# A change to a kernel

A Trainium2 kernel in Tile. Each change is traced through the code before it is run; then its result is given, and at the end why.

## The inputs

From the reference program:

~~~python
D_MODEL = 1024
BATCH = 1
SEQ = 512
DEPTH = 1
CHUNK = 64
N_META = 16
Q_BLOCK = 128
A_HEADS = 8
A_KV_HEADS = 2
A_HEAD_DIM = 64
IDX_HEADS = 8
IDX_DIM = 32
TOPK_MAX = 256
A_Q = A_HEADS * A_HEAD_DIM
A_KV = A_KV_HEADS * A_HEAD_DIM
IDX_Q = IDX_HEADS * IDX_DIM
A_COLS = A_Q + 2 * A_KV + IDX_Q + IDX_DIM + IDX_HEADS
R_HEADS = 8
R_HEAD_DIM = 64
R_WIDTH = R_HEADS * R_HEAD_DIM
W_LORA = 64
A_LORA = 64
G_LORA = 128
R_COLS = 3 * R_WIDTH + W_LORA + A_LORA + G_LORA
GN_EPS = 64e-5
GATE_COLS = 2 * D_MODEL
IN_COLS = A_COLS + R_COLS + GATE_COLS
N_EXPERTS = 16
N_GROUPS = 4
EXPERTS_PER_GROUP = N_EXPERTS // N_GROUPS
TOP_K_EXPERTS = 2
D_EXPERT = 512
LN_EPS = 1e-5
ALPHA = (2 * DEPTH) ** 0.25
BETA = (8 * DEPTH) ** -0.25
kernel_name = 'hybrid_dsa_rwkv7_grouped_moe_deepnorm'
~~~

## The kernel

This version passes the check below. Parts that the changes do not touch are left out, as marked.

~~~python
import math
from contextlib import ExitStack
import concourse.bass as bass
import concourse.tile as tile
from concourse import mybir
from concourse._compat import with_exitstack
F32 = mybir.dt.float32
F32R = mybir.dt.float32r
I32 = mybir.dt.int32
AF = mybir.ActivationFunctionType
ALU = mybir.AluOpType
AX = mybir.AxisListType
PSUM = bass.MemoryType.PSUM
DRAM = bass.MemoryType.DRAM
D = 1024
KT = 8
T = 512
NM = 16
NTOK = T + NM
HA = NM + 256
NCH = 9
LN_EPS = 1e-5
GN_EPS = 64e-5
ALPHA = 2.0 ** 0.25
# ... lines 25 to 30 stand in the diff
TOPK = 128
INADM, PICKED, NOTSEL = -1e38, -3e38, -1e30
SD = math.exp(-0.5)
CG, CMU, CW0, CA0, CKK, CKA, CRK, CGG, CGB = 0, 16, 30, 34, 38, 42, 46, 50, 54
NCOL = 58
@with_exitstack
def trunk(ctx, tc, I, out, probe=None):
    nc = tc.nc
    V, A, G, PE, SP = nc.vector, nc.scalar, nc.gpsimd, nc.tensor, nc.sync
    probe = probe or (lambda *a: None)
    const = ctx.enter_context(tc.tile_pool(name="const", bufs=1))
    ps = ctx.enter_context(tc.tile_pool(name="ps", bufs=1, space=PSUM))
    dram = ctx.enter_context(tc.tile_pool(name="dram", bufs=1, space=DRAM))
    def bank(name, tag="ps"):
        return ps.tile([128, 512], F32, name=name, tag=tag, bufs=BANKS[tag])
    jp = const.tile([128, 128], I32, name="jp")
    G.iota(jp, pattern=[[1, 128]], base=0, channel_multiplier=-1)
    ident = const.tile([128, 128], F32, name="ident")
    V.tensor_scalar(ident, jp, 0.0, None, op0=ALU.is_equal)
    tp = const.tile([128, 2, 64], I32, name="tp")
    G.iota(tp, pattern=[[0, 2], [1, 64]], base=0, channel_multiplier=-1)
    gmask = const.tile([128, 2, 64], F32, name="gmask")
    for h in range(2):
        hs = slice(h * 64, h * 64 + 64)
        V.tensor_scalar(gmask[hs, 0, :], tp[hs, 0, :], float(-64 * h), None, op0=ALU.is_ge)
        V.tensor_scalar(gmask[hs, 1, :], tp[hs, 1, :], float(-64 * h), None, op0=ALU.is_gt)
    bones = const.tile([128, 128], F32, name="bones")
    V.memset(bones, 0.0)
    V.memset(bones[0:64, 0:64], 1.0)
    V.memset(bones[64:128, 64:128], 1.0)
    rmask = const.tile([128, NCH, 64], F32, name="rmask")
    V.memset(rmask, 1.0)
    V.memset(rmask[:, :, 0:1], 0.0)
    wr = const.tile([128, KT, NE], F32, name="wr")
# ... lines 65 to 68 left out
    V.tensor_scalar(lower, jp, 0.0, None, op0=ALU.is_gt)
    dec16 = const.tile([128, NE], F32, name="dec16")
    G.iota(dec16, pattern=[[-1, NE]], base=NE, channel_multiplier=0, allow_small_or_imprecise_dtypes=True)
    tok1 = const.tile([128, 4], F32, name="tok1")
    G.iota(tok1, pattern=[[128, 4]], base=1, channel_multiplier=1, allow_small_or_imprecise_dtypes=True)
    slotr = const.tile([128, 128], F32, name="slotr")
    G.iota(slotr, pattern=[[1, 128]], base=0, channel_multiplier=0, allow_small_or_imprecise_dtypes=True)
    sdat = const.tile([128, 4, NE, 2], F32, name="sdat")
    dummy = const.tile([128, 1], F32, name="dummy")
    G.iota(dummy, pattern=[[0, 1]], base=T + 1, channel_multiplier=1, allow_small_or_imprecise_dtypes=True)
# ... lines 79 to 83 left out
    wst = ctx.enter_context(tc.tile_pool(name="wst", bufs=2))
# ... lines 85 to 91 left out
    cols = const.tile([128, NCOL], F32, name="cols")
# ... lines 93 to 99 left out
    def rstd_of(dst, var, eps, n):
        V.tensor_scalar(dst, var, eps, None, op0=ALU.add)
        G.tensor_tensor(dst, dst, nhalf[:n, 0:dst.shape[-1]], op=ALU.pow)
    def normalize(pool, x, n, eng):
        st = pool.tile([128, 2, 6], F32, name="bst", bufs=2)
        for j in range(2):
            V.bn_stats(st[:n, j, :], x[:n, j * 512:(j + 1) * 512])
        mv = pool.tile([128, 4], F32, name="bmv", bufs=2)
        V.bn_aggr(mv[:n, 0:2], st[:n])
        rstd_of(mv[:n, 2:3], mv[:n, 1:2], LN_EPS, n)
        if eng is A:
            V.scalar_tensor_tensor(mv[:n, 3:4], mv[:n, 0:1], -1.0, mv[:n, 2:3], op0=ALU.mult, op1=ALU.mult)
            A.activation(x[:n], x[:n], AF.Identity, scale=mv[:n, 2:3], bias=mv[:n, 3:4])
        else:
            V.tensor_scalar(x[:n], x[:n], mv[:n, 0:1], mv[:n, 2:3], op0=ALU.subtract, op1=ALU.mult)
    xts = {}
    for i in (0, 4, 1, 2, 3):
        xts[i] = xin.tile([128, D], F32, name="xt", bufs=5)
        SP.dma_start(xts[i][:NM if i == 4 else 128], I["meta"] if i == 4 else I["x"][i * 128:(i + 1) * 128, :])
# ... lines 119 to 121 left out
    A.dma_start(cols, I["cols"])
    for i in (0, 4, 1, 2, 3):
        n = NM if i == 4 else 128
# ... lines 125 to 127 left out
        (V if i == 4 else G).tensor_add(xt[:n], xt[:n], lnb[:n])
        if i == 4:
            p = bank("tr")
            pv = p.rearrange("p (k t) -> p k t", k=32)[:, 0:KT, :]
            for k in range(KT):
                PE.transpose(pv[:, k, :], xt[:n, k * 128:(k + 1) * 128], ident[:n, :n])
            A.activation(hthi[:, :, 0:NM], pv, AF.Copy)
            V.tensor_tensor(htlo[:, :, 0:NM], pv, hthi[:, :, 0:NM], op=ALU.subtract)
        else:
            SP.dma_start(h_dram[i * 128:(i + 1) * 128, :], xt)
            for half in range(2):
                p = bank("tr")
                pv = p.rearrange("p (k t) -> p k t", k=4)
                for k in range(4):
                    kk = half * 4 + k
                    PE.transpose(pv[:, k, :], xt[:, kk * 128:(kk + 1) * 128], ident)
                sl = (slice(None), slice(half * 4, half * 4 + 4), slice(NM + i * 128, NM + (i + 1) * 128))
                A.activation(hthi[sl], pv, AF.Copy)
                V.tensor_tensor(htlo[sl], pv, hthi[sl], op=ALU.subtract)
    acc_dram = dram.tile([T + 128, D], F32, name="acc_dram")
    zt = xin.tile([128, D], F32, name="zt", tag="xt", bufs=5)
    G.memset(zt, 0.0)
# ... lines 150 to 171 stand in the diff
        pa, pb = bank("pa", "acc"), bank("pb", "acc")
        proj(pa[:, 0:HA], hi, lo, 0, HA)
        proj(pb[:, 0:256], hi, lo, HA, NTOK)
        return pa[:, 0:HA], pb[:, 0:256]
    def proj_real(t):
        hi, lo = wtile(t)
        pa = bank("pa", "acc")
        proj(pa, hi, lo, NM, NTOK)
        return pa
    rkstack = hts.enter_context(ExitStack())
    rk = rkstack.enter_context(tc.tile_pool(name="rk", bufs=1))
    rt = rkstack.enter_context(tc.tile_pool(name="rt", bufs=1))
    omm = const.tile([128, 14], F32, name="omm")
    V.tensor_scalar(omm, cols[:, CMU:CMU + 14], -1.0, 1.0, op0=ALU.mult, op1=ALU.add)
    hcol = const.tile([128, 24], F32, name="hcol")
    V.tensor_scalar(hcol[:, 0:8], cols[:, CW0:CW0 + 8], 0.5, None, op0=ALU.mult)
    V.tensor_scalar(hcol[:, 8:12], cols[:, CKA:CKA + 4], 0.5, None, op0=ALU.mult)
    V.tensor_scalar(hcol[:, 12:16], cols[:, CKA:CKA + 4], -0.5, 1.0, op0=ALU.mult, op1=ALU.add)
    V.tensor_scalar(hcol[:, 16:20], cols[:, CKK:CKK + 4], -1.0, None, op0=ALU.mult)
    V.tensor_scalar(hcol[:, 20:24], cols[:, CKK:CKK + 4], 0.5, None, op0=ALU.mult)
    hsel = const.tile([128, 32], F32, name="hsel")
    V.memset(hsel, 0.0)
    V.memset(hsel[0:64, 0:1], 1.0)
    V.memset(hsel[64:128, 1:2], 1.0)
    waup = const.tile([128, 512], F32, name="waup")
# ... lines 197 to 296 stand in the diff
        V.scalar_tensor_tensor(bk[:, :, 0:64], sq, hcol[:, 20 + p:21 + p], e2, op0=ALU.mult, op1=ALU.mult)
# ... lines 298 to 337 stand in the diff
        for b in range(2):
            bs = slice(b * 32, b * 32 + 32)
            SP.dma_start(rho[b * Q:b * Q + Q], H.ssc.rearrange("h c t -> (h c) t")[:, bs])
            SP.dma_start(lp[b * Q:b * Q + Q], lsc[:, bs, bs])
        V.reciprocal(rho[:NQ], rho[:NQ])
        mt = rk.tile([128, 32, 32], F32, name="mt")
        G.memset(mt, 0.0)
        G.memset(mt.rearrange("p a b -> p (a b)")[:, 0:1024:33], 1.0)
        tmp = rk.tile([128, 256], F32, name="tmp")
        V.tensor_tensor(lp[:NQ], lp[:NQ], rho[:NQ].unsqueeze(2).to_broadcast([NQ, 32, 32]), op=ALU.mult)
        for s in range(31):
            n_, m_ = 31 - s, s + 1
            tv = tmp[:NQ, 0:n_ * m_].rearrange("p (a b) -> p a b", a=n_)
            V.tensor_tensor(tv, lp[:NQ, s, s + 1:32].unsqueeze(2).to_broadcast([NQ, n_, m_]),
                            mt[:NQ, s, 0:m_].unsqueeze(1).to_broadcast([NQ, n_, m_]), op=ALU.mult)
# ... lines 353 to 360 stand in the diff
        SP.dma_start(pm1[0:32], msc.rearrange("q j s -> j q s"))
        for b in range(2):
            SP.dma_start(gq[b * 32:b * 32 + 32, :, 64 + b * 32:96 + b * 32],
                         fsc[b * Q:b * Q + Q].rearrange("q s t -> s q t"))
        for q0 in range(0, Q, 16):
            m = min(16, Q - q0)
            b = bank("pmg").rearrange("p (q s) -> p q s", q=16)
            for q in range(m):
                PE.matmul(b[32:64, q, :], gq[0:32, q0 + q, 96:128], pm1[0:32, q0 + q, :], start=True, stop=True)
            A.activation(pm1[32:64, q0:q0 + m], b[32:64, 0:m], AF.Copy)
        for q0 in range(0, Q, 16):
            m = min(16, Q - q0)
            b = bank("pmh").rearrange("p (q s) -> p q s", q=16)
# ... lines 374 to 430 stand in the diff
                PE.matmul(yb[h % 2][ts, h // 2, :], rav[hs, h // 2, c, 0:64], ds[hs, h // 2, :],
# ... lines 432 to 476 stand in the diff
        proj(b[0:40, 0:t1 - t0], wihi, wilo, t0, t1, 40)
        A.activation(kw[0:40, t0:t1], b[0:40, 0:t1 - t0], AF.Copy)
    kir = sel.tile([128, NTOK], F32, name="kir")
    for r in range(4):
        A.dma_start(kir[32 * r:32 * r + 32], kw[0:32])
    wtm = sel.tile([128, 4, 8], F32, name="wtm")
    b = bank("pwi")
    for i in range(4):
        PE.transpose(b[:, 8 * i:8 * i + 8], kw[32:40, NM + i * 128:NM + i * 128 + 128], ident[32:40, 32:40])
    V.tensor_copy(wtm, b.rearrange("p (i h) -> p i h", h=8)[:, 0:4, :])
    qit = sel.tile([128, 2, T], F32, name="qit")
# ... lines 488 to 494 stand in the diff
        A.activation(qt[:, t, :], pa, AF.Copy)
    kt_ = qk.tile([128, NTOK], F32, name="kt_")
    vt = qk.tile([128, NTOK], F32, name="vt", tag="gst", bufs=2)
    for t, dst in ((20, kt_), (21, vt)):
        pa, pb = proj_all(t)
        A.activation(dst[:, 0:HA], pa, AF.Copy)
        A.activation(dst[:, HA:NTOK], pb, AF.Copy)
    vtm = qk.tile([128, 5, 128], F32, name="vtm")
    b = bank("pv")
    for j in range(4):
        PE.transpose(b[:, j * 128:(j + 1) * 128], vt[:, j * 128:(j + 1) * 128], ident)
    V.tensor_copy(vtm[:, 0:4, :], b.rearrange("p (j f) -> p j f", j=4))
# ... lines 507 to 512 stand in the diff
    biases = []
    def select(i):
        n = NM + 128 * (i + 1)
        acc = sel.tile([128, n], F32, name="acc%d" % i)
        for h in range(8):
            g, r = divmod(h, 4)
            for t0, t1 in segs(i):
                b = bank("psc", "at")
                PE.matmul(b[:, 0:t1 - t0], qit[32 * r:32 * r + 32, g, i * 128:i * 128 + 128],
                          kir[32 * r:32 * r + 32, t0:t1], start=True, stop=True)
                rl = sel.tile([128, NTOK], F32, name="rl", bufs=2)
                A.activation(rl[:, 0:t1 - t0], b[:, 0:t1 - t0], AF.Relu)
                if h == 0:
                    V.tensor_scalar(acc[:, t0:t1], rl[:, 0:t1 - t0], wtm[:, i, 0:1], None, op0=ALU.mult)
                else:
                    V.scalar_tensor_tensor(acc[:, t0:t1], rl[:, 0:t1 - t0], wtm[:, i, h:h + 1], acc[:, t0:t1],
                                           op0=ALU.mult, op1=ALU.add)
        G.memset(acc[0:64, n - 64:n], INADM)
        m8 = sel.tile([128, 8], F32, name="m8", bufs=2)
        for _ in range(TOPK // 8):
            V.max(m8, acc[:, 0:n])
            V.match_replace(acc[:, 0:n], m8, acc[:, 0:n], PICKED)
        V.tensor_scalar(acc, acc, PICKED, NOTSEL, op0=ALU.is_gt, op1=ALU.mult)
        G.memset(acc[0:64, n - 64:n], NOTSEL)
        biases.append(acc)
# ... lines 538 to 556 stand in the diff
    atstack = hts.enter_context(ExitStack())
    at = atstack.enter_context(tc.tile_pool(name="at", bufs=1, reuse_waits="tile"))
    oahi = mgp.tile([128, 4, T], F32R, name="oahi")
    oalo = mgp.tile([128, 4, T], F32R, name="oalo")
    def attend(i):
        n = NM + 128 * (i + 1)
        S = at.tile([128, 8, NTOK], F32, name="S", bufs=2)
        mx = at.tile([128, 16], F32, name="mx", bufs=2)
        sm = at.tile([128, 16], F32, name="sm", bufs=2)
        for t in range(4):
            for g in range(2):
                h = t + 4 * g
                for si, (t0, t1) in enumerate(segs(i)):
                    b = bank("psq", "at")
                    PE.matmul(b[:, 0:t1 - t0], qt[g * 64:g * 64 + 64, t, i * 128:(i + 1) * 128],
                              kt_[g * 64:g * 64 + 64, t0:t1], start=True, stop=True)
                    V.tensor_tensor_reduce(S[:, h, t0:t1], b[:, 0:t1 - t0], biases[i][:, t0:t1], 0.125,
                                           mx[:, h:h + 1] if si else -3e38, ALU.add, ALU.max, mx[:, h:h + 1])
                V.tensor_scalar(mx[:, 8 + h:9 + h], mx[:, h:h + 1], -1.0, None, op0=ALU.mult)
                A.activation(S[:, h, 0:n], S[:, h, 0:n], AF.Exp, bias=mx[:, 8 + h:9 + h], accum_out=sm[:, h:h + 1])
                V.reciprocal(sm[:, 8 + h:9 + h], sm[:, h:h + 1])
                V.tensor_scalar(S[:, h, 0:n], S[:, h, 0:n], sm[:, 8 + h:9 + h], None, op0=ALU.mult)
        o = bank("po")
        for j in range(i + 2):
            kk = 128 if j <= i else NM
            pT = at.tile([128, 8, 128], F32, name="pT", bufs=3)
            for g in range(2):
                b = bank("ppt")
                for t in range(4):
                    PE.transpose(b[0:kk, t * 128:(t + 1) * 128], S[:, 4 * g + t, j * 128:j * 128 + kk], ident)
                bv = b[0:kk].rearrange("p (h q) -> p h q", h=4)
                if g:
                    V.tensor_copy(pT[0:kk, 4:8], bv)
                else:
                    A.activation(pT[0:kk, 0:4], bv, AF.Copy)
            for g in range(2):
                PE.matmul(o[g * 64:g * 64 + 64, :], vtm[0:kk, j, g * 64:g * 64 + 64],
                          pT[0:kk, 4 * g:4 * g + 4, :], start=(j == 0), stop=(j == i + 1))
        ov = o.rearrange("p (h q) -> p h q", h=4)
        A.activation(oahi[:, :, i * 128:(i + 1) * 128], ov, AF.Copy)
        V.tensor_tensor(oalo[:, :, i * 128:(i + 1) * 128], ov, oahi[:, :, i * 128:(i + 1) * 128], op=ALU.subtract)
# ... lines 598 to 601 left out
    V.tensor_scalar(hbg, cols[:, CG:CG + 16], 0.5, None, op0=ALU.mult)
    for t in range(16):
        pa = proj_real(22 + t)
        gs_ = qk.tile([128, T], F32, name="gs_", tag="gst", bufs=2)
        c = 8 * (t % 2) + t // 2
        A.activation(gs_, pa, AF.Tanh, scale=0.5, bias=hbg[:, c:c + 1])
        SP.dma_start(g_dram[t], gs_)
# ... lines 609 to 611 left out
    A.activation(obhi, obt, AF.Copy)
    G.tensor_tensor(oblo, obt, obhi, op=ALU.subtract)
# ... lines 614 to 619 left out
    def fetch(k):
        for _ in range(k):
# ... lines 622 to 625 left out
            SP.dma_start(r, I["we"][e, c])
# ... lines 627 to 630 left out
    mthi = mtp.tile([128, KT, T], F32R, name="mthi")
    mtlo = mtp.tile([128, KT, T], F32R, name="mtlo")
    mg2s = ctx.enter_context(ExitStack())
    mg2 = mg2s.enter_context(tc.tile_pool(name="mg2", bufs=1, reuse_waits="tile"))
    for d in range(KT):
        gts = []
        for g in range(2):
            gt_ = mg2.tile([128, T], F32, name="gt%d" % g, bufs=2)
            SP.dma_start(gt_, g_dram[2 * d + g])
            gts.append(gt_)
        hi, lo = wtile(38 + d)
        ms = []
        for g, (xh, xl) in enumerate(((oahi, oalo), (obhi, oblo))):
# ... lines 644 to 650 stand in the diff
        V.scalar_tensor_tensor(mtlo[:, d, :], gts[0], 0.5, mthi[:, d, :], op0=ALU.mult, op1=ALU.subtract)
    mg2s.close()
    mgs.close()
    front = ctx.enter_context(ExitStack())
    po = front.enter_context(tc.tile_pool(name="po", bufs=1, reuse_waits="tile"))
    SP.dma_start(wr, I["w_router"])
    SP.dma_start(brt, I["b_router"].partition_broadcast(128))
    l1g, l1b = [po.tile([128, D], F32, name=n) for n in ("l1g", "l1b")]
    SP.dma_start(l1g, I["ln1_g"].partition_broadcast(128))
    SP.dma_start(l1b, I["ln1_b"].partition_broadcast(128))
    fetch(RA)
    hxs = []
    for i in range(4):
        hx = po.tile([128, D], F32, name="hx", bufs=4)
        SP.dma_start(hx, h_dram[i * 128:(i + 1) * 128, :])
        hxs.append(hx)
    x1_dram = dram.tile([T, D], F32, name="x1_dram")
    def route(i, hx):
        normalize(po, hx, 128, A)
        V.tensor_mul(hx, hx, l1g)
        (V if i == 3 else G).tensor_add(hx, hx, l1b)
        SP.dma_start(x1_dram[i * 128:(i + 1) * 128, :], hx)
        ax = wst.tile([128, D], F32, name="ax", tag="wraw", bufs=3)
        A.activation(ax, hx, AF.Copy, scale=ALPHA)
        SP.dma_start(acc_dram[i * 128:(i + 1) * 128, :], ax)
        probe("x1%d" % i, hx)
        xt_ = po.tile([128, KT, 128], F32, name="x1t", bufs=1)
        for hh in range(2):
            b = bank("pxt")
            for k in range(4):
                PE.transpose(b[:, k * 128:(k + 1) * 128], hx[:, (hh * 4 + k) * 128:(hh * 4 + k + 1) * 128], ident)
            A.activation(xt_[:, hh * 4:hh * 4 + 4, :], b.rearrange("p (k t) -> p k t", k=4), AF.Copy)
        b = bank("plg")
        for k in range(KT):
            PE.matmul(b[:, 0:NE], xt_[:, k, :], wr[:, k, :], start=(k == 0), stop=(k == KT - 1))
# ... lines 686 to 688 left out
        V.tensor_tensor(sl.rearrange("p g j -> p (g j)"), s, brt, op=ALU.add)
# ... lines 690 to 709 left out
        V.tensor_tensor(sm, s, mk, op=ALU.mult)
# ... lines 711 to 728 left out
    for u in range(8):
        r = wst.tile([128, D], F32, name="wraw", bufs=3)
        SP.dma_start(r, I["w_t"][46 + u])
        hi = po.tile([128, 2, 512], F32R, name="woh", bufs=5)
        lo = po.tile([128, 2, 512], F32R, name="wol", bufs=5)
        rv = r.rearrange("p (k f) -> p k f", k=2)
        A.activation(hi, rv, AF.Copy)
        V.tensor_tensor(lo, rv, hi, op=ALU.subtract)
        wos.append((hi, lo))
        if u == 3 or u == 7:
            hh = u // 4
            cs_ = slice(hh * 512, hh * 512 + 512)
            for i in range(4):
                b = bank("pmx", "acc")
                for k in range(KT):
                    hi, lo = wos[4 * hh + k // 2]
                    for j, (x, w) in enumerate(((mthi, hi), (mthi, lo), (mtlo, hi))):
                        PE.matmul(b, x[:, k, i * 128:(i + 1) * 128], w[:, k % 2, :],
                                  start=(k == 0 and j == 0), stop=(k == KT - 1 and j == 2))
                V.scalar_tensor_tensor(hxs[i][:, cs_], hxs[i][:, cs_], ALPHA, b, op0=ALU.mult, op1=ALU.add)
                if hh:
                    route(i, hxs[i])
    probe("sdat", sdat.rearrange("p i e c -> p (i e c)"))
# ... lines 752 to 754 left out
    me = moe.enter_context(tc.tile_pool(name="me", bufs=2, reuse_waits="tile"))
    rings[1] = moe.enter_context(tc.tile_pool(name="mwb", bufs=1, reuse_waits="tile"))
    xgs = [me.tile([128, D], F32, name="xg%d" % j, bufs=1) for j in range(2)]
    for t in xgs:
        G.memset(t, 0.0)
# ... lines 760 to 762 left out
    def slots(e):
# ... lines 764 to 767 left out
            PE.matmul(b[:, 0:2], oh[:, i, :], sdat[:, i, e, :], start=(i == 0), stop=(i == 3))
        sd = me.tile([128, 4], F32, name="sd")
        V.tensor_copy(sd[:, 0:2], b[:, 0:2])
        V.tensor_copy(gate[:, e:e + 1], sd[:, 1:2])
        V.tensor_scalar(sd[:, 2:3], sd[:, 0:1], 0.0, OOB, op0=ALU.is_equal, op1=ALU.mult)
# ... lines 773 to 784 stand in the diff
                             in_offset=bass.IndirectOffsetOnAxis(ap=gix[:, e:e + 1], axis=0),
                             bounds_check=T - 1, oob_is_err=False)
        xh = me.tile([128, KT, 128], F32R, name="xh")
        xl = me.tile([128, KT, 128], F32R, name="xl")
        for hh in range(2):
            b = bank("pet")
            for k in range(4):
                PE.transpose(b[:, k * 128:(k + 1) * 128], xg_[:, (hh * 4 + k) * 128:(hh * 4 + k + 1) * 128], ident)
            bv = b.rearrange("p (k t) -> p k t", k=4)
            A.activation(xh[:, hh * 4:hh * 4 + 4, :], bv, AF.Copy)
            V.tensor_tensor(xl[:, hh * 4:hh * 4 + 4, :], bv, xh[:, hh * 4:hh * 4 + 4, :], op=ALU.subtract)
        return xh, xl
    def up(e, w, xhl):
        xh, xl = xhl
# ... lines 799 to 811 stand in the diff
        A.activation(hid, h1, AF.Silu)
        V.scalar_tensor_tensor(hid, hid, gate[:, e:e + 1], h3, op0=ALU.mult, op1=ALU.mult)
        b = bank("pht")
        for k in range(4):
            PE.transpose(b[:, k * 128:(k + 1) * 128], hid[:, k * 128:(k + 1) * 128], ident)
        hh_ = me.tile([128, 4, 128], F32R, name="hh_")
        hl_ = me.tile([128, 4, 128], F32R, name="hl_")
        bv = b.rearrange("p (k t) -> p k t", k=4)
        A.activation(hh_, bv, AF.Copy)
        V.tensor_tensor(hl_, bv, hh_, op=ALU.subtract)
        return hh_, hl_
    def down(e, hhl):
        hh_, hl_ = hhl
        yb_ = [bank("py0"), bank("py1")]
        for c in range(2):
# ... lines 827 to 837 stand in the diff
            A.activation(y[:, hh * 512:hh * 512 + 512], yb_[hh], AF.Copy)
        G.indirect_dma_start(out=acc_dram[:, :],
                             out_offset=bass.IndirectOffsetOnAxis(ap=six[:, e:e + 1], axis=0),
                             in_=y, in_offset=None, compute_op=ALU.add)
    fetch(RB)
# ... lines 843 to 860 left out
    with tc.tile_pool(name="fin", bufs=1) as fin:
        l2g, l2b = [fin.tile([128, D], F32, name=n) for n in ("l2g", "l2b")]
        SP.dma_start(l2g, I["ln2_g"].partition_broadcast(128))
        SP.dma_start(l2b, I["ln2_b"].partition_broadcast(128))
        for i in range(4):
            z = fin.tile([128, D], F32, name="z", bufs=4)
            SP.dma_start(z, acc_dram[i * 128:(i + 1) * 128, :])
# ... lines 868 to 870 left out
            SP.dma_start(out[i * 128:(i + 1) * 128, :], z)
    over = nc.values_load(cnti[0:1, 0:1], min_val=0, max_val=T)
    with tc.If(over > CAP):
        with tc.tile_pool(name="fb", bufs=1) as fb, tc.tile_pool(name="fw", bufs=2) as fw:
            xT = fb.tile([128, KT, T], F32, name="fxT")
            ya = fb.tile([128, 4, D], F32, name="fya")
            G.memset(ya, 0.0)
            g2, b2 = [fb.tile([128, D], F32, name=n) for n in ("fg2", "fb2")]
            SP.dma_start(g2, I["ln2_g"].partition_broadcast(128))
# ... lines 880 to 895 left out
            with tc.For_i(0, NE, 1) as ev:
# ... lines 897 to 900 left out
                for i in range(4):
                    hb = [bank("fh1", "acc"), bank("fh3", "acc")]
# ... lines 903 to 934 left out
def _layout(inp):
# ... lines 936 to 956 left out
    cols = [_tiles(a["b_gate"][0], 16), _tiles(mu[1536:1664], 1), _tiles(mu[1664:1792], 1),
# ... lines 958 to 990 left out
~~~

## The check

Each version is built for the chip and then run in the instruction-level simulator with its race detector on. The run must end, and the outputs must be finite and agree with the reference within bounds. A version can fail by a data race, a semaphore race, a deadlock, NaN or inf, wrong values, a read of memory that it has not written, or a refusal by the build. The simulator fills memory that was never written with NaN and refuses most reads of bytes that still belong to an earlier tile. Tile gives a tile its slot at its first write; tiles of one tag take their slots in the order in which the code first writes them, while other ready work may be reordered; a deadlock over slots is found when the kernel is built. The race detector takes semaphore waits and drains, with what follows from them, as order. Queue order serves between TensorE's matmuls and transposes, except in the row-tile case below; on another engine it does not order a compute instruction's write after an earlier compute instruction's read, whatever the distance. It also counts as data races, when nothing orders them, two engines on one PSUM bank and 32-partition quadrant, reads included; two matmuls from different row tiles of one tiling mode into one bank and quadrant; and two Pool instructions in which different Q7 cores both read or both write the same 16 partitions, the cores being counted from each operand's start partition. A wait on an engine's compute instruction covers its earlier compute instructions. Most reads of SBUF or PSUM bytes last written under another tensor's name are refused, padding included.

## Change 1, to the kernel above

~~~diff
--- before.py
+++ after.py
@@ -25,6 +25,8 @@
 NE = 16
 BANKS = {"acc": 2, "ps": 4, "at": 2}
 RA, RB = 8, 8
+UB = 3
+WB = 4
 CAP = 128
 BIG = 1e4
 OOB = 100000.0
@@ -150,22 +152,28 @@
     G.dma_start(acc_dram[T:T + 128, :], zt)
     xstack.close()
     raws = {}
+    def split(src, eng):
+        hi = wst.tile([128, 512], F32R, name="whi", bufs=WB)
+        lo = wst.tile([128, 512], F32R, name="wlo", bufs=WB)
+        A.activation(hi, src, AF.Copy)
+        eng.tensor_tensor(lo, src, hi, op=ALU.subtract)
+        return hi, lo
     def wtile(t):
         if t not in raws:
             r = wst.tile([128, KT * 128], F32, name="wraw", bufs=3)
             SP.dma_start(r, I["w_t"][t])
             raws[t] = r
         r = raws.pop(t)
-        hi = wst.tile([128, KT, 128], F32R, name="whi", bufs=2)
-        lo = wst.tile([128, KT, 128], F32R, name="wlo", bufs=2)
-        rv = r.rearrange("p (k c) -> p k c", k=KT)
-        A.activation(hi, rv, AF.Copy)
-        G.tensor_tensor(lo, rv, hi, op=ALU.subtract)
-        return hi, lo
+        hs, ls = [], []
+        for half in range(2):
+            h, l = split(r[:, half * 512:half * 512 + 512], G)
+            hs.append(h.rearrange("p (k c) -> p k c", k=4))
+            ls.append(l.rearrange("p (k c) -> p k c", k=4))
+        return hs, ls
     def proj(dst, hi, lo, t0, t1, m=128):
         for k in range(KT):
             for j, (w, x) in enumerate(((hi, hthi), (hi, htlo), (lo, hthi))):
-                PE.matmul(dst, w[:, k, 0:m], x[:, k, t0:t1],
+                PE.matmul(dst, w[k // 4][:, k % 4, 0:m], x[:, k, t0:t1],
                           start=(k == 0 and j == 0), stop=(k == KT - 1 and j == 2))
     def proj_all(t):
         hi, lo = wtile(t)
@@ -197,100 +205,88 @@
     A.dma_start(waup, I["waup"])
     gup = const.tile([128, 512], F32, name="gup")
     A.dma_start(gup, I["gup"])
-    u_dram = dram.tile([12, 128, 257], F32, name="u_dram")
-    def project(t, spill):
+    def project(t):
         pa, pb = proj_all(t)
-        ua = rt.tile([128, 1 + HA], F32, name="ua", bufs=2)
-        V.memset(ua[:, 0:1], 0.0)
-        A.activation(ua[:, 1:1 + HA], pa, AF.Copy)
-        ub = rt.tile([128, 257], F32, name="ub", bufs=2)
-        V.tensor_copy(ub[:, 0:1], ua[:, HA:HA + 1])
-        A.activation(ub[:, 1:257], pb, AF.Copy)
-        if spill is not None:
-            SP.dma_start(u_dram[spill], ub)
-        return ua, ub
+        u = rt.tile([128, 1 + NTOK], F32, name="u", bufs=UB)
+        V.memset(u[:, 0:1], 0.0)
+        A.activation(u[:, 1:1 + HA], pa, AF.Copy)
+        A.activation(u[:, 1 + HA:1 + NTOK], pb, AF.Copy)
+        return u
     def shift(u, j, parts):
-        n = u.shape[-1] - 1
-        t1 = rt.tile([128, HA], F32, name="t1", bufs=1)
-        V.tensor_scalar(t1[:, 0:n], u[:, 1:1 + n], omm[:, j:j + 1], None, op0=ALU.mult)
+        t1 = rt.tile([128, NTOK], F32, name="t1", bufs=1)
+        V.tensor_scalar(t1, u[:, 1:1 + NTOK], omm[:, j:j + 1], None, op0=ALU.mult)
         mu = cols[:, CMU + j:CMU + j + 1]
         for dst, a, b in parts:
             V.scalar_tensor_tensor(dst, u[:, a:b], mu, t1[:, a:b], op0=ALU.mult, op1=ALU.add)
     xs = rk.tile([128, NTOK], F32, name="xs")
-    ua, ub = project(2, None)
-    shift(ua, 0, [(xs[:, 0:HA], 0, HA)])
-    shift(ub, 0, [(xs[:, HA:NTOK], 0, 256)])
+    shift(project(2), 0, [(xs, 0, NTOK)])
     A.activation(xs[0:64, :], xs[0:64, :], AF.Tanh)
     xg = rk.tile([128, T], F32, name="xg")
-    ua, ub = project(3, None)
-    shift(ua, 1, [(xg[:, 0:256], NM, HA)])
-    shift(ub, 1, [(xg[:, 256:512], 0, 256)])
+    shift(project(3), 1, [(xg, NM, NTOK)])
     A.activation(xg, xg, AF.Tanh, scale=0.5)
     V.tensor_scalar(xg, xg, 0.5, 0.5, op0=ALU.mult, op1=ALU.add)
     obt = qk.tile([128, 4, T], F32, name="obt")
     class Half:
         pass
+    W = NCH * 64
+    Q = 4 * NCH
+    NQ = 2 * Q
     def open_half(hf):
         H = Half()
         H.hf = hf
-        H.n = 5 - hf
-        H.r0 = 1 - hf
-        H.w = H.n * 64
-        H.rav = rk.tile([128, 4, H.n, 192], F32, name="rav")
-        H.gram = rk.tile([128, 8, H.n, 128], F32, name="gram")
-        H.bkt = rk.tile([128, H.n, 512], F32, name="bkt")
-        H.avt = rk.tile([128, H.n, 512], F32, name="avt")
-        H.dc = rk.tile([128, 4, H.n], F32, name="dc", bufs=2)
-        H.ssc = dram.tile([8, H.n, 64], F32, name="ssc", tag="ssc%d" % hf)
+        H.rav = rk.tile([128, 2, NCH, 192], F32, name="rav")
+        H.gram = rk.tile([128, 4, NCH, 128], F32, name="gram")
+        H.bkt = rk.tile([128, NCH, 256], F32, name="bkt")
+        H.avt = rk.tile([128, NCH, 256], F32, name="avt")
+        H.dc = rk.tile([128, 2, NCH], F32, name="dc")
+        H.ssc = dram.tile([4, NCH, 64], F32, name="ssc%d" % hf)
         return H
     def fl(t):
         return t.rearrange("p c t -> p (c t)")
     def pair_ops(H, p, us):
-        hf, n, w = H.hf, H.n, H.w
+        pl = p % 2
         cp = slice(p * 128, (p + 1) * 128)
-        o = 64 if hf == 0 else 0
-        nn = HA if hf == 0 else 256
-        rv = H.rav[:, p]
+        cl = slice(pl * 128, (pl + 1) * 128)
+        rv = H.rav[:, pl]
         def T3(name):
-            return rt.tile([128, n, 64], F32, name=name)
+            return rt.tile([128, NCH, 64], F32, name=name)
         def parts(dst):
-            if hf:
-                return [(dst, 0, 256)]
-            return [(dst[:, 0, 0:NM], 0, NM), (dst[:, 1:5, :], NM, HA)]
+            return [(dst[:, 0, 0:NM], 0, NM), (dst[:, 1:NCH, :], NM, NTOK)]
         sg, ta = T3("sg"), T3("ta")
         for dst, ro, cb, pad in ((sg, 0, p, -1.0), (ta, 64, 4 + p, 0.0)):
-            b = bank("pwa")
-            PE.matmul(b[:, 0:nn], waup[ro:ro + 64, cp], xs[ro:ro + 64, (0 if hf == 0 else HA):(HA if hf == 0 else NTOK)],
-                      start=True, stop=True)
-            if hf == 0:
-                G.memset(dst[:, 0, NM:64], pad)
-                A.activation(dst[:, 0, 0:NM], b[:, 0:NM], AF.Tanh, scale=0.5, bias=hcol[:, cb:cb + 1])
-            A.activation(fl(dst)[:, o:w], b[:, nn - 256:nn], AF.Tanh, scale=0.5, bias=hcol[:, cb:cb + 1])
+            G.memset(dst[:, 0, NM:64], pad)
+            for t0, t1 in ((0, HA), (HA, NTOK)):
+                b = bank("pwa")
+                PE.matmul(b[:, 0:t1 - t0], waup[ro:ro + 64, cp], xs[ro:ro + 64, t0:t1], start=True, stop=True)
+                if t0 == 0:
+                    A.activation(dst[:, 0, 0:NM], b[:, 0:NM], AF.Tanh, scale=0.5, bias=hcol[:, cb:cb + 1])
+                A.activation(fl(dst)[:, 64 + max(t0 - NM, 0):48 + t1], b[:, t1 - t0 - 256:t1 - t0], AF.Tanh, scale=0.5,
+                             bias=hcol[:, cb:cb + 1])
         V.tensor_scalar(fl(sg), fl(sg), 0.5, 0.5, op0=ALU.mult, op1=ALU.add)
         cs = T3("cs")
-        V.tensor_tensor_scan(fl(cs), fl(rmask)[:, 0:w], fl(sg), 0.0, op0=ALU.mult, op1=ALU.add)
-        A.activation(H.dc[:, p, :], cs[:, :, 63], AF.Exp, scale=-SD)
-        ct = rt.tile([128, n], F32, name="ct", bufs=2)
+        V.tensor_tensor_scan(fl(cs), fl(rmask), fl(sg), 0.0, op0=ALU.mult, op1=ALU.add)
+        A.activation(H.dc[:, pl, :], cs[:, :, 63], AF.Exp, scale=-SD)
+        ct = rt.tile([128, NCH], F32, name="ct", bufs=2)
         V.tensor_copy(ct, cs[:, :, 63])
-        V.tensor_tensor(cs, cs, ct.unsqueeze(2).to_broadcast([128, n, 64]), op=ALU.subtract)
-        bk = rt.tile([128, n, 128], F32, name="bk")
+        V.tensor_tensor(cs, cs, ct.unsqueeze(2).to_broadcast([128, NCH, 64]), op=ALU.subtract)
+        bk = rt.tile([128, NCH, 128], F32, name="bk")
         e2 = bk[:, :, 64:128]
         A.activation(e2, cs, AF.Exp, scale=SD)
         A.activation(rv[:, :, 0:64], cs, AF.Exp, scale=-SD)
         V.tensor_tensor(fl(sg), fl(cs), fl(sg), op=ALU.subtract)
         A.activation(rv[:, :, 64:128], sg, AF.Exp, scale=-SD)
         kf, rf, sq = T3("kf"), T3("rf"), T3("sq")
-        if hf == 0:
-            G.memset(kf[:, 0, NM:64], 0.0)
-            G.memset(rf[:, 0, :], 0.0)
-            G.memset(rv[:, 0, 128 + NM:192], 0.0)
-        shift(us[0](), 2 + p, parts(kf if hf == 0 else fl(kf)))
+        G.memset(kf[:, 0, NM:64], 0.0)
+        G.memset(rf[:, 0, NM:64], 0.0)
+        G.memset(rv[:, 0, 128 + NM:192], 0.0)
+        shift(us[0](), 2 + p, parts(kf))
         A.activation(fl(sq), fl(kf), AF.Square, scale=cols[:, CKK + p:CKK + p + 1])
-        b = bank("pss")
-        PE.matmul(b[0:32, 0:w], hsel, fl(sq), start=True, stop=True)
-        ss = rt.tile([32, 320], F32, name="ss")
-        V.tensor_scalar(ss[0:2, 0:w], b[0:2, 0:w], 1e-24, None, op0=ALU.max)
-        SP.dma_start(H.ssc[2 * p:2 * p + 2].rearrange("h c t -> h (c t)"), ss[0:2, 0:w])
+        ss = rt.tile([32, W], F32, name="ss", tag="cs")
+        for t0, t1 in ((0, 320), (320, W)):
+            b = bank("pss")
+            PE.matmul(b[0:32, 0:t1 - t0], hsel, fl(sq)[:, t0:t1], start=True, stop=True)
+            V.tensor_scalar(ss[0:2, t0:t1], b[0:2, 0:t1 - t0], 1e-24, None, op0=ALU.max)
+        SP.dma_start(H.ssc[2 * pl:2 * pl + 2].rearrange("h c t -> h (c t)"), ss[0:2])
         V.scalar_tensor_tensor(rv[:, :, 64:128], kf, hcol[:, 16 + p:17 + p], rv[:, :, 64:128],
                                op0=ALU.mult, op1=ALU.mult)
         V.scalar_tensor_tensor(fl(sq), fl(ta), 1.0, fl(kf), op0=ALU.add, op1=ALU.mult)
@@ -298,40 +294,34 @@
         V.tensor_scalar(fl(ta), fl(ta), hcol[:, 8 + p:9 + p], hcol[:, 12 + p:13 + p], op0=ALU.mult, op1=ALU.add)
         G.tensor_mul(fl(kf), fl(kf), fl(ta))
         G.tensor_mul(bk[:, :, 64:128], kf, e2)
-        if hf:
-            shift(us[1](), 6 + p, [(fl(rf), 0, 256)])
-        else:
-            shift(us[1](), 6 + p, [(rf[:, 1:5, :], NM, HA)])
+        shift(us[1](), 6 + p, parts(rf))
         G.tensor_mul(rv[:, :, 0:64], rf, rv[:, :, 0:64])
-        V.scalar_tensor_tensor(fl(rf)[:, o:w], fl(rf)[:, o:w], cols[:, CRK + p:CRK + p + 1],
-                               fl(kf)[:, o:w], op0=ALU.mult, op1=ALU.mult)
+        V.scalar_tensor_tensor(fl(rf)[:, 64:W], fl(rf)[:, 64:W], cols[:, CRK + p:CRK + p + 1],
+                               fl(kf)[:, 64:W], op0=ALU.mult, op1=ALU.mult)
         shift(us[2](), 10 + p, parts(rv[:, :, 128:192]))
-        for c0 in range(0, n, 4):
-            m = min(4, n - c0)
+        for c0 in range(0, NCH, 4):
+            m = min(4, NCH - c0)
             for h in range(2):
                 hs = slice(h * 64, h * 64 + 64)
                 b = bank("pgr").rearrange("p (c t) -> p c t", c=4)
                 for c in range(m):
                     PE.matmul(b[:, c, :], bk[hs, c0 + c, :], rv[hs, c0 + c, 0:128], start=True, stop=True)
-                V.tensor_tensor(H.gram[:, 2 * p + h, c0:c0 + m, :], b[:, 0:m, :],
+                V.tensor_tensor(H.gram[:, 2 * pl + h, c0:c0 + m, :], b[:, 0:m, :],
                                 gmask.rearrange("p a t -> p (a t)").unsqueeze(1).to_broadcast([128, m, 128]),
                                 op=ALU.mult)
             for src, dst, so in ((bk, H.bkt, 0), (rv, H.avt, 64)):
                 b = bank("ptm").rearrange("p (c t) -> p c t", c=4)
                 for c in range(m):
                     PE.transpose(b[:, c, :], src[:, c0 + c, so:so + 128], ident)
-                A.activation(dst[:, c0:c0 + m, cp], b[:, 0:m, :], AF.Copy)
+                A.activation(dst[:, c0:c0 + m, cl], b[:, 0:m, :], AF.Copy)
         b = bank("pbn")
-        PE.matmul(b[:, 0:256], bones, fl(rf)[:, o:w], start=True, stop=True)
-        V.tensor_tensor(rv[:, n - 4:n, 128:192], b[:, 0:256].rearrange("p (c t) -> p c t", c=4),
-                        rv[:, n - 4:n, 128:192], op=ALU.mult)
-    def core(H, S):
-        hf, n, r0 = H.hf, H.n, H.r0
-        gram, bkt, avt, rav = H.gram, H.bkt, H.avt, H.rav
-        Q = 8 * n
-        NQ = 2 * Q
+        PE.matmul(b, bones, fl(rf)[:, 64:W], start=True, stop=True)
+        V.tensor_tensor(rv[:, 1:NCH, 128:192], b.rearrange("p (c t) -> p c t", c=8), rv[:, 1:NCH, 128:192], op=ALU.mult)
+    def solve(H):
+        hf = H.hf
+        gram, avt, rav = H.gram, H.avt, H.rav
         gq = gram.rearrange("p h c f -> p (h c) f")
-        lsc = dram.tile([Q, 64, 64], F32, name="lsc", tag="lsc%d" % hf)
+        lsc = dram.tile([Q, 64, 64], F32, name="lsc%d" % hf)
         lp = rk.tile([128, 32, 32], F32, name="lp")
         rho = rk.tile([128, 32], F32, name="rho")
         SP.dma_start(lsc.rearrange("q s t -> s q t"), gq[0:64, :, 64:128])
@@ -353,8 +343,8 @@
             V.tensor_tensor(mt[:NQ, s + 1:32, 0:m_], mt[:NQ, s + 1:32, 0:m_], tv, op=ALU.add)
         V.tensor_tensor(mt[:NQ], mt[:NQ], rho[:NQ].unsqueeze(2).to_broadcast([NQ, 32, 32]), op=ALU.mult)
         V.tensor_copy(lp[:NQ].rearrange("p s t -> p t s"), mt[:NQ])
-        fsc = dram.tile([NQ, 32, 32], F32, name="fsc", tag="fsc%d" % hf)
-        msc = dram.tile([Q, 32, 32], F32, name="msc", tag="msc%d" % hf)
+        fsc = dram.tile([NQ, 32, 32], F32, name="fsc%d" % hf)
+        msc = dram.tile([Q, 32, 32], F32, name="msc%d" % hf)
         SP.dma_start(msc, mt[0:Q])
         SP.dma_start(fsc, lp[:NQ])
         pm1 = rk.tile([64, Q, 32], F32, name="pm1", tag="mt")
@@ -374,57 +364,62 @@
             for q in range(m):
                 PE.matmul(b[0:32, q, :], pm1[32:64, q0 + q, :], gq[32:64, q0 + q, 96:128], start=True, stop=True)
             A.activation(gq[0:32, q0:q0 + m, 96:128], b[0:32, 0:m], AF.Copy)
-        for g in range(2):
-            b = bank("pwt").rearrange("p (a c t) -> p a c t", a=2, c=4)
-            for a in range(2):
-                for h in range(2):
-                    hh = 4 * g + 2 * a + h
-                    for c in range(4):
-                        PE.matmul(b[h * 64:h * 64 + 64, a, c, :], avt[0:64, r0 + c, hh * 64:hh * 64 + 64],
-                                  gram[0:64, hh, r0 + c, 64:128], start=True, stop=True)
-            A.activation(rav[:, 2 * g:2 * g + 2, r0:n, 64:128], b, AF.Copy)
-        for c in range(n):
-            b = bank("px")
-            for h in range(8):
-                PE.matmul(b[0:64, h * 64:h * 64 + 64], gram[64:128, h, c, 64:128], avt[64:128, c, h * 64:h * 64 + 64],
-                          start=True, stop=True)
-            x0 = rk.tile([64, 512], F32, name="x0", tag="lp")
-            A.activation(x0, b[0:64], AF.Copy)
-            b = bank("pu")
-            for h in range(8):
-                PE.matmul(b[0:64, h * 64:h * 64 + 64], gram[0:64, h, c, 64:128], x0[:, h * 64:h * 64 + 64],
-                          start=True, stop=True)
-            A.activation(avt[0:64, c, :], b[0:64], AF.Copy)
+        for c0 in range(0, NCH, 2):
+            m = min(2, NCH - c0)
+            b = bank("px").rearrange("p (c h f) -> p c h f", c=2, h=4)
+            for c in range(m):
+                for h in range(4):
+                    PE.matmul(b[0:64, c, h, :], gram[64:128, h, c0 + c, 64:128], avt[64:128, c0 + c, h * 64:h * 64 + 64],
+                              start=True, stop=True)
+            x0 = rk.tile([64, 2, 4, 64], F32, name="x0", tag="lp")
+            A.activation(x0[:, 0:m], b[0:64, 0:m], AF.Copy)
+            if c0 == 0:
+                for a in range(2):
+                    bw = bank("pwt").rearrange("p (c t) -> p c t", c=8)
+                    for h in range(2):
+                        hh = 2 * a + h
+                        for c in range(8):
+                            PE.matmul(bw[h * 64:h * 64 + 64, c, :], avt[0:64, 1 + c, hh * 64:hh * 64 + 64],
+                                      gram[0:64, hh, 1 + c, 64:128], start=True, stop=True)
+                    A.activation(rav[:, a, 1:NCH, 64:128], bw, AF.Copy)
+            b = bank("pu").rearrange("p (c h f) -> p c h f", c=2, h=4)
+            for c in range(m):
+                for h in range(4):
+                    PE.matmul(b[0:64, c, h, :], gram[0:64, h, c0 + c, 64:128], x0[:, c, h, :], start=True, stop=True)
+            A.activation(avt[0:64, c0:c0 + m, :], b[0:64, 0:m].rearrange("p c h f -> p c (h f)"), AF.Copy)
+    def chain(H):
+        hf = H.hf
+        gram, bkt, avt, rav = H.gram, H.bkt, H.avt, H.rav
+        S = None
         yb = None
-        for c in range(n):
-            real = c >= r0
-            if real:
-                ds = rt.tile([128, 4, 64], F32, name="ds", bufs=2)
-                V.tensor_tensor(ds, S, H.dc[:, :, c].unsqueeze(2).to_broadcast([128, 4, 64]), op=ALU.mult)
-                av = avt[0:64, c, :].rearrange("p (a b f) -> p a b f", a=4, b=2)
+        for c in range(NCH):
+            if c:
+                ds = rt.tile([128, 2, 64], F32, name="ds", bufs=2)
+                V.tensor_tensor(ds, S, H.dc[:, :, c].unsqueeze(2).to_broadcast([128, 2, 64]), op=ALU.mult)
+                av = avt[0:64, c, :].rearrange("p (a b f) -> p a b f", a=2, b=2)
                 for h in range(2):
                     hs = slice(h * 64, h * 64 + 64)
-                    b = bank("pcu").rearrange("p (a f) -> p a f", a=8)[0:64, 0:4, :]
-                    for pp in range(4):
-                        PE.matmul(b[:, pp, :], rav[hs, pp, c, 64:128], ds[hs, pp, :], start=True, stop=True)
+                    b = bank("pcu").rearrange("p (a f) -> p a f", a=8)[0:64, 0:2, :]
+                    for a in range(2):
+                        PE.matmul(b[:, a, :], rav[hs, a, c, 64:128], ds[hs, a, :], start=True, stop=True)
                     V.tensor_tensor(av[:, :, h, :], b, av[:, :, h, :], op=ALU.add)
-            if not (hf and c == n - 1):
-                b = bank("pcs").rearrange("p (a f) -> p a f", a=8)[:, 0:4, :]
-                for h in range(8):
+            if c < NCH - 1:
+                b = bank("pcs").rearrange("p (a f) -> p a f", a=8)[:, 0:2, :]
+                for h in range(4):
                     PE.matmul(b[(h % 2) * 64:(h % 2) * 64 + 64, h // 2, :], bkt[:, c, h * 64:h * 64 + 64],
                               avt[:, c, h * 64:h * 64 + 64], start=True, stop=True)
-                S = rk.tile([128, 4, 64], F32, name="S", bufs=2)
-                if real:
+                S = rk.tile([128, 2, 64], F32, name="S", bufs=2)
+                if c:
                     V.tensor_tensor(S, b, ds, op=ALU.add)
                 else:
                     V.tensor_copy(S, b)
-            if not real:
+            if not c:
                 continue
-            cr = c - r0
+            cr = c - 1
             if cr % 2 == 0:
-                yb = [bank("pcy").rearrange("p (a f) -> p a f", a=8)[:, 0:4, :] for _ in range(2)]
+                yb = [bank("pcy").rearrange("p (a f) -> p a f", a=8)[:, 0:2, :] for _ in range(2)]
             ts = slice((cr % 2) * 64, (cr % 2) * 64 + 64)
-            for h in range(8):
+            for h in range(4):
                 hs = slice((h % 2) * 64, (h % 2) * 64 + 64)
                 PE.matmul(yb[h % 2][ts, h // 2, :], gram[:, h, c, 0:64], avt[:, c, h * 64:h * 64 + 64],
                           start=True, stop=False)
@@ -432,45 +427,47 @@
                           start=False, stop=True)
             if cr % 2 == 0:
                 continue
-            i = hf * 2 + cr // 2
-            st = rt.tile([128, 8, 6], F32, name="gst", bufs=2)
-            mv = rt.tile([128, 24], F32, name="gmv", bufs=2)
-            for h in range(8):
+            i = cr // 2
+            st = rt.tile([128, 4, 6], F32, name="gst", bufs=2)
+            mv = rt.tile([128, 12], F32, name="gmv", bufs=2)
+            for h in range(4):
                 V.bn_stats(st[:, h, :], yb[h % 2][:, h // 2, :])
                 V.bn_aggr(mv[:, 2 * h:2 * h + 2], st[:, h, :])
-            rstd_of(mv[:, 16:24], mv[:, 1:16:2], GN_EPS, 128)
-            ytm = rt.tile([128, 512], F32, name="ytm", bufs=1)
-            for h in range(8):
+            rstd_of(mv[:, 8:12], mv[:, 1:8:2], GN_EPS, 128)
+            ytm = rt.tile([128, 256], F32, name="ytm", bufs=1)
+            for h in range(4):
                 V.tensor_scalar(ytm[:, h * 64:h * 64 + 64], yb[h % 2][:, h // 2, :],
-                                mv[:, 2 * h:2 * h + 1], mv[:, 16 + h:17 + h], op0=ALU.subtract, op1=ALU.mult)
+                                mv[:, 2 * h:2 * h + 1], mv[:, 8 + h:9 + h], op0=ALU.subtract, op1=ALU.mult)
             b = bank("pyt")
-            for p in range(4):
-                PE.transpose(b[:, p * 128:(p + 1) * 128], ytm[:, p * 128:(p + 1) * 128], ident)
-            for p in range(4):
-                A.activation(obt[:, p, i * 128:(i + 1) * 128], b[:, p * 128:(p + 1) * 128], AF.Identity,
+            for pl in range(2):
+                PE.transpose(b[:, pl * 128:(pl + 1) * 128], ytm[:, pl * 128:(pl + 1) * 128], ident)
+            for pl in range(2):
+                p = 2 * hf + pl
+                A.activation(obt[:, p, i * 128:(i + 1) * 128], b[:, pl * 128:(pl + 1) * 128], AF.Identity,
                              scale=cols[:, CGG + p:CGG + p + 1], bias=cols[:, CGB + p:CGB + p + 1])
-        for p in range(4):
-            y = obt[:, p, hf * 256:hf * 256 + 256]
-            yc = y.rearrange("p (c t) -> p c t", c=4)
-            G.tensor_add(yc, yc, rav[:, p, r0:n, 128:192])
+        for pl in range(2):
+            p = 2 * hf + pl
+            y = obt[:, p, :]
+            yc = y.rearrange("p (c t) -> p c t", c=8)
+            G.tensor_add(yc, yc, rav[:, pl, 1:NCH, 128:192])
             b = bank("pg")
-            PE.matmul(b[:, 0:256], gup[:, p * 128:(p + 1) * 128], xg[:, hf * 256:hf * 256 + 256], start=True, stop=True)
-            V.tensor_tensor(y, y, b[:, 0:256], op=ALU.mult)
-        return S
-    HA_ = open_half(0)
-    for p in range(4):
-        us = []
-        for j in range(3):
-            def get(j=j):
-                return project(4 + 3 * p + j, 3 * p + j)[0]
-            us.append(get)
-        pair_ops(HA_, p, us)
+            PE.matmul(b, gup[:, p * 128:(p + 1) * 128], xg, start=True, stop=True)
+            V.tensor_tensor(y, y, b, op=ALU.mult)
+    def pair(H, p):
+        us = [lambda j=j: project(4 + 3 * p + j) for j in range(3)]
+        pair_ops(H, p, us)
+    H = open_half(0)
+    pair(H, 0)
+    pair(H, 1)
+    solve(H)
     wir = wst.tile([128, KT, 40], F32, name="wir", tag="wraw", bufs=3)
     SP.dma_start(wir, I["w_i"])
-    wihi = wst.tile([128, KT, 40], F32R, name="wihi", tag="whi", bufs=2)
-    wilo = wst.tile([128, KT, 40], F32R, name="wilo", tag="wlo", bufs=2)
-    A.activation(wihi, wir, AF.Copy)
-    V.tensor_tensor(wilo, wir, wihi, op=ALU.subtract)
+    wihi = [wst.tile([128, 4, 40], F32R, name="wihi", tag="whi", bufs=WB) for _ in range(2)]
+    wilo = [wst.tile([128, 4, 40], F32R, name="wilo", tag="wlo", bufs=WB) for _ in range(2)]
+    for half in range(2):
+        wv = wir[:, half * 4:half * 4 + 4, :]
+        A.activation(wihi[half], wv, AF.Copy)
+        V.tensor_tensor(wilo[half], wv, wihi[half], op=ALU.subtract)
     kw = sel.tile([64, NTOK], F32, name="kw", tag="rl", bufs=2)
     for t0, t1 in ((0, HA), (HA, NTOK)):
         b = bank("pi", "acc")
@@ -488,7 +485,6 @@
     for g in range(2):
         pa = proj_real(g)
         A.activation(qit[:, g, :], pa, AF.Copy)
-    S = core(HA_, None)
     qt = qk.tile([128, 4, T], F32, name="qt")
     for t in range(4):
         pa = proj_real(16 + t)
@@ -507,6 +503,14 @@
     b = bank("pv")
     PE.transpose(b[0:NM, 0:128], vt[:, 512:NTOK], ident)
     V.tensor_copy(vtm[0:NM, 4, :], b[0:NM, 0:128])
+    chain(H)
+    H = open_half(1)
+    pair(H, 2)
+    pair(H, 3)
+    solve(H)
+    chain(H)
+    for p in range(4):
+        probe("ob%d" % p, obt[:, p, :])
     def segs(i):
         n = NM + 128 * (i + 1)
         return [(0, n)] if n <= 512 else [(0, HA), (HA, n)]
@@ -538,19 +542,6 @@
         probe("bias%d" % i, acc)
     for i in range(4):
         select(i)
-    HB_ = open_half(1)
-    for p in range(4):
-        us = []
-        for j in range(3):
-            def get(j=j):
-                u = rt.tile([128, 257], F32, name="ul", tag="ua", bufs=2)
-                SP.dma_start(u, u_dram[3 * p + j])
-                return u
-            us.append(get)
-        pair_ops(HB_, p, us)
-    core(HB_, S)
-    for p in range(4):
-        probe("ob%d" % p, obt[:, p, :])
     rkstack.close()
     mgs = ctx.enter_context(ExitStack())
     mgp = mgs.enter_context(tc.tile_pool(name="mgp", bufs=1, side="right", reuse_waits="tile"))
@@ -644,7 +635,7 @@
             b = bank("pbr", "acc")
             for k in range(4):
                 for j, (w, x) in enumerate(((hi, xh), (hi, xl), (lo, xh))):
-                    PE.matmul(b, w[:, 4 * g + k, :], x[:, k, :], start=(k == 0 and j == 0), stop=(k == 3 and j == 2))
+                    PE.matmul(b, w[g][:, k, :], x[:, k, :], start=(k == 0 and j == 0), stop=(k == 3 and j == 2))
             V.scalar_tensor_tensor(gts[g], gts[g], 1.0, b, op0=ALU.add, op1=ALU.mult)
         G.tensor_add(gts[0], gts[0], gts[1])
         A.activation(mthi[:, d, :], gts[0], AF.Copy, scale=0.5)
@@ -773,12 +764,6 @@
         V.scalar_tensor_tensor(gix[:, e:e + 1], sd[:, 0:1], -1.0, sd[:, 2:3], op0=ALU.add, op1=ALU.add)
         V.tensor_scalar(sd[:, 3:4], sd[:, 0:1], 0.0, dummy, op0=ALU.is_equal, op1=ALU.mult)
         V.scalar_tensor_tensor(six[:, e:e + 1], sd[:, 0:1], -1.0, sd[:, 3:4], op0=ALU.add, op1=ALU.add)
-    def split(src, eng):
-        hi = wst.tile([128, 1024], F32R, name="ehi", tag="whi", bufs=2)
-        lo = wst.tile([128, 1024], F32R, name="elo", tag="wlo", bufs=2)
-        A.activation(hi, src, AF.Copy)
-        eng.tensor_tensor(lo, src, hi, op=ALU.subtract)
-        return hi, lo
     def prep(e):
         xg_ = xgs[e % 2]
         G.indirect_dma_start(out=xg_, out_offset=None, in_=x1_dram[:, :],
@@ -799,13 +784,11 @@
         hb = bank("ph%d" % w, "acc")
         for c in range(2):
             r = ring.pop((e, 2 * w + c))
-            for u in range(2):
-                hi, lo = split(r[:, u * 1024:(u + 1) * 1024], G if (u and c and w) else V)
-                for k in range(2):
-                    kk = 4 * c + 2 * u + k
-                    for j, (x, ww) in enumerate(((xh, hi), (xh, lo), (xl, hi))):
-                        PE.matmul(hb, x[:, kk, :], ww[:, k * 512:(k + 1) * 512],
-                                  start=(kk == 0 and j == 0), stop=(kk == KT - 1 and j == 2))
+            for k in range(4):
+                hi, lo = split(r[:, k * 512:k * 512 + 512], G if k == 2 else V)
+                kk = 4 * c + k
+                for j, (x, ww) in enumerate(((xh, hi), (xl, hi), (xh, lo))):
+                    PE.matmul(hb, x[:, kk, :], ww, start=(kk == 0 and j == 0), stop=(kk == KT - 1 and j == 2))
         return hb
     def hidden(e, h1, h3):
         hid = me.tile([128, 512], F32, name="hid", bufs=1)
@@ -827,11 +810,10 @@
             r = ring.pop((e, 4 + c))
             for k in range(2):
                 kk = 2 * c + k
-                hi, lo = split(r[:, k * 1024:(k + 1) * 1024], G if (k and c) else V)
                 for hh in range(2):
-                    ws = slice(hh * 512, hh * 512 + 512)
-                    for j, (x, ww) in enumerate(((hh_, hi), (hh_, lo), (hl_, hi))):
-                        PE.matmul(yb_[hh], x[:, kk, :], ww[:, ws],
+                    hi, lo = split(r[:, k * 1024 + hh * 512:k * 1024 + hh * 512 + 512], G if hh and k else V)
+                    for j, (x, ww) in enumerate(((hh_, hi), (hl_, hi), (hh_, lo))):
+                        PE.matmul(yb_[hh], x[:, kk, :], ww,
                                   start=(kk == 0 and j == 0), stop=(kk == 3 and j == 2))
         y = wst.tile([128, D], F32, name="y", tag="wraw", bufs=3)
         for hh in range(2):
~~~

### Trace

1. Hunks in order.
- Constants `UB = 3`, `WB = 4`.
- `split` moves up; tags `whi`/`wlo` become [128,512] F32R with 4 slots; `wtile` returns two halves; `proj` indexes `w[k // 4][:, k % 4]`.
- `u_dram` goes; `project` returns one `u` [128,529]; `shift` covers 528 tokens.
- A half is now 2 pairs over 9 chunks (W=576, Q=36, NQ=72). `rav`, `gram`, `bkt`, `avt`, `dc`, `ssc` are reshaped, and `dc` drops to 1 slot.
- `pair_ops`: two "pwa" banks for each of `sg` and `ta`, two "pss" banks, `ss` on tag `cs`, changed `rf` memset, full-bank "pbn".
- `core` splits into `solve` (px, x0, pwt, pu reordered) and `chain`.
- `wihi`/`wilo` become lists. Half 1 moves ahead of `select`.
- Merge indexes `w[g][:, k, :]`; `up`/`down` split in 512-column pieces.

2. Weights. Half `k // 4`, block `k % 4` starts at column (k//4)·512+(k%4)·128 = k·128, the old block k. One `wtile` takes 2 of 4 slots per tag and its matmuls need only those two. Merge: old block `4*g+k` equals `w[g][:, k, :]`. `wihi[half]` is [128,4,40], read as `w[k//4][:, k%4, 0:40]`. Bytes per tag: 4×2 KiB = old 2×4 KiB.

3. `up`: old column u·1024+k·512 carried kk=4c+2u+k; new column k·512 carries kk=4c+k, the same map. `down`: column k·1024+hh·512 as before. `yb_[0]`, `yb_[1]` are separate banks, each with `start` at kk=0, j=0. The order of the three terms changes.

4. `project`/`shift`. `u[:,0]`=0, columns 1..272 from `pa`, 273..528 from `pb`. For token a, `u[:, a]` is token a−1 and `t1[:, a]` is token a. Token 272 reads `u[:,272]`, token 271, which the removed `ub[:, 0:1]` copy used to supply. The part (16,528) holds 512 elements against `dst[:, 1:9, :]` = 8×64.

5. `sg`/`ta`. t0=0: target 64:320, source `b[:, 16:272]`. t0=272: target 64+256=320 to 48+528=576, source `b[:, 0:256]`. With 0:16 and the pad memset 16:64, all 576 columns are written. `rmask` is [128,9,64], matching the scan.

6. `rf` chunk 0. The memset now covers 16:64 only; `parts(rf)` writes `rf[:,0,0:16]`, so the full read in `G.tensor_mul(rv[:, :, 0:64], rf, ...)` finds written bytes. Does a nonzero r in chunk 0 leak? It lands in `gram[:, h, 0, 0:64]` and `rav[.., 0, 0:64]`, read only by the "pcy" matmuls, which `if not c: continue` skips for c=0. The exponents restart per chunk through `rmask[:, :, 0:1]`=0, so 64 steps bound them.

7. Can `ss` on tag `cs` (1 slot) deadlock? Last readers of `cs`: the two Exp activations and `V.tensor_tensor(fl(sg), fl(cs), fl(sg))`, all before `ss` is first written. Both take 2304 bytes. Pair p+1's scan waits for the `ssc` DMA, which needs only `ss`. Rows `ss[0:2]` are filled over 0:320 and 320:576 before that DMA. `ssc[2*pl:2*pl+2]` covers 0..3; `rho` takes 36 rows per b, 72 in all.

8. Gram and transposes. c0=0,4,8 with m=4,4,1. Each h has its own "pgr" bank, so the two row tiles never share one. `gram` index 2·pl+h ≤ 3; `cl` ≤ 256. "pbn": N=512 fills one bank, viewed c=8 against `rv[:, 1:9, 128:192]`.

9. `solve` middle. The q0 loop runs 0,16,32 with m=16,16,4. `pm1` is 36·32·4=4608 bytes on tag `mt`; the tag is sized to that maximum, and `pm1` follows the `msc` and `lp` reads of `mt`.

10. `solve` tail. Does "pu" overwrite `avt[0:64]` before "pwt" reads it? At c0=0 both "pwt" banks are traced before the first "pu" copy and read chunks 1..8. "px" reads only `avt[64:128]`, which nothing here overwrites. "px" uses rows 64:128 throughout one bank, "pu" and "pwt" rows 0:64 throughout theirs. At c0=8, m=1: `x0[:, 0:1]` written, only c=0 read. `x0` on tag `lp` (1 slot) waits for the `fsc` DMA, then for the previous "pu" matmuls. Banks at c0=0: px is released after the `x0` copy, each pwt after its copy. `bw` is fully written: 2 column tiles × 8 chunks × 64.

11. `chain`. c=0: `S` copied from "pcs". c=1: `ds`, two "pcu" banks, "pcs", `yb` opened (cr=0). c=2: `yb` holds 2 of 4 "ps" slots; pcu, pcs and pyt pass through the other 2, each freed by its own reader. c=8: no "pcs"; cr=7, i=3, `obt[:, p, 384:512]`. Accumulation in `yb[h%2][ts, h//2]`: start, then stop, before the next `start` in that bank and quadrant. The second matmul uses rows `hs`, fixed per bank; its partner uses all 128 rows. `mv[:, 1:8:2]` gives 4 variances into 8:12. The printed `rstd_of` reads `nhalf[:, 0:4]`, narrower than before.

12. Half 1 reuses the single slots of `rav`, `gram`, `bkt`, `avt`, `dc`. All their half-0 readers sit in `chain(H)`, traced before `open_half(1)`. Does `chain` 0 need a slot that half 1 holds? It uses `ds`, `gst`, `gmv`, `ytm`, `S`, not shared with `pair_ops`, and "ps" banks are taken in code order. `obt` pairs 0,1 come from half 0, pairs 2,3 from half 1, before `obhi` reads it.

13. Space, per partition. `rk`: `rav` 15360→13824, `gram` 20480→18432, `bkt` and `avt` 10240→9216 each, `pm1` 5120→4608, `S` 2048→1024: about −7168 bytes. `rt` old: ua 2×1092, ub 2×1028, t1 1088, six T3 6×1280, bk 2560, ss 1280, ds 2048, ytm 2048, gst/gmv 576 = 21520. New: u 3×2116, t1 2112, six T3 6×2304, bk 4608, ds 1024, ytm 1024, gst/gmv 288 = 29228: +7708. Net growth is about 540 bytes plus padding. The sizes of `hts`, `sel`, `qk` and the weight rings sit partly in lines left out, so the total cannot be formed.

14. Neighbours on Pool. The new unconditional memsets and the half-width `lo` subtractions all start at partition 0, so each Q7 core keeps its 16 partitions. The removed `u_dram` DMAs carried their own data waits.

15. Weighing. No traced index, slot order or bank use fails. The riskiest new access is the "pwt" read of `avt[0:64, 1 + c]` inside a loop that overwrites `avt[0:64]`; `if c0 == 0:` placed ahead of the "pu" copy closes it. The open risk is SBUF room, with growth of roughly half a KiB; a slot cycle ranks below it. The version is expected to pass.

Verdict before the run: it passes the check (chance of passing: 72 in 100).

### Result

The version passed the check.

## Why change 1 passed

A near version failed with a data race:

~~~text
PsumBankConflict: PSUM bank conflict (core 0): PE WRITE(pcu_1816) and the earlier PE WRITE(pcu_1816) both use PSUM bank 0, partitions 0-31, and nothing orders them: the earlier instruction is PE instruction #1069 and engine PE is only synchronized with PE instructions through #1057. PSUM collision: two Tensor Engine matmuls from different row tiles (stationary operands at SBUF partitions 0 and 64, tiling mode 64x64) write the same PSUM bank quadrant (partitions 0-63 and 0-63) without ordering. The PE array runs different row tiles of one tiling mode concurrently; on trn2 this is NRT error 1004 (PSUM_COLLISION) at 4 or more fp32 columns per matmul and silently wrong sums at 1-2 columns.
[cut]
~~~

From that version to this one:

~~~diff
--- before.py
+++ after.py
@@ -397,10 +397,11 @@
                 ds = rt.tile([128, 2, 64], F32, name="ds", bufs=2)
                 V.tensor_tensor(ds, S, H.dc[:, :, c].unsqueeze(2).to_broadcast([128, 2, 64]), op=ALU.mult)
-                b = bank("pcu")[0:64, 0:256]
-                for h in range(4):
-                    hs = slice((h % 2) * 64, (h % 2) * 64 + 64)
-                    PE.matmul(b[:, h * 64:h * 64 + 64], rav[hs, h // 2, c, 64:128], ds[hs, h // 2, :],
-                              start=True, stop=True)
-                V.tensor_tensor(avt[0:64, c, :], b, avt[0:64, c, :], op=ALU.add)
+                av = avt[0:64, c, :].rearrange("p (a b f) -> p a b f", a=2, b=2)
+                for h in range(2):
+                    hs = slice(h * 64, h * 64 + 64)
+                    b = bank("pcu").rearrange("p (a f) -> p a f", a=8)[0:64, 0:2, :]
+                    for a in range(2):
+                        PE.matmul(b[:, a, :], rav[hs, a, c, 64:128], ds[hs, a, :], start=True, stop=True)
+                    V.tensor_tensor(av[:, :, h, :], b, av[:, :, h, :], op=ALU.add)
             if c < NCH - 1:
                 b = bank("pcs").rearrange("p (a f) -> p a f", a=8)[:, 0:2, :]
~~~

The tightest place is the "pcu" step in `chain`. Its stationary operand `rav[hs, a, c, 64:128]` starts at partition 0 for h=0 and at 64 for h=1, two row tiles, while both outputs go to PSUM partitions `0:64`. The passing version calls `b = bank("pcu")` inside `for h in range(2):`, so each row tile has its own tile, and both matmuls into it share one `hs`. The kernel before the change had the same per-h bank.

The near version took one `b = bank("pcu")[0:64, 0:256]` and looped `for h in range(4)` with `hs` set by `h % 2`. Rows 0, 64, 0, 64 then wrote columns 0:64, 64:128, 128:192 and 192:256 of one bank. The message matches: both writes are `pcu_1816`, bank 0, operands at partitions 0 and 64, mode 64x64. It does not name the heads; the pair is likely h=0 and h=1.

The rule comes from the message, and the Trainium skill ("PSUM — Partial Sum Buffer") agrees: different row tiles may not write one bank and quadrant at once. At 4 or more fp32 columns per matmul trn2 raises error 1004; these write 64. Disjoint columns do not help, and TensorE queue order does not order row tiles. No chip run is shown.

The trace in hindsight. Two steps overstate, though their conclusions hold. Step 12 puts all half-0 readers of the reused tiles in `chain(H)`, but `pair_ops` reads `rav` and `solve` reads `gram` and `avt`; only the last readers sit in `chain`, and all are traced before `open_half(1)`. Step 6 has `rav[.., 0, 0:64]` read only by the "pcy" matmuls, but the "pgr" matmuls read it too, through `rv[hs, c0 + c, 0:128]`, which is how it reaches `gram`. Step 11 covered the deciding place only as "two "pcu" banks", without saying that they separate row tiles 0 and 64; steps 8 and 10 applied that rule to "pgr", "px", "pu" and "pwt". Step 15 ranked the "pwt" read riskiest instead. Step 13 recounts to −7168, 21520, 29228 and +540 but could not form a total, as pool sizes are left out. The width of `nhalf` in step 11 also rests on left-out lines. The result settles SBUF room and the slot cycle: the build accepted both.

To carry over. When a change regroups K=64 matmuls into PSUM tiles, list the start partition of each stationary operand per `bank()` call. Operands at 0 and 64 in one tiling mode that write the same partitions of one bank need separate tiles, or a wait or an explicit drain between them, even on disjoint columns.
